# A change to a kernel

A Trainium2 kernel in raw Bass. Each change is traced through the code before it is run; then its result is given, and at the end why.

## The inputs

From the reference program:

~~~python
D_MODEL = 1024
BATCH = 1
SEQ = 256
DEPTH = 2
N_BRANCH = 4
MIX_W = D_MODEL // N_BRANCH
HEAD_DIM = 64
CONV_A_K = 31
NA_HEADS = MIX_W // HEAD_DIM
NA_ROWS = 8
NA_COLS = 16
GRID_W = 64
DIL_HEADS = MIX_W // HEAD_DIM
DIL_PAIRS = ((128, 1), (512, 4), (2048, 16))
SWA_Q_HEADS = MIX_W // HEAD_DIM
SWA_KV_HEADS = SWA_Q_HEADS // 2
SWA_WINDOW = 128
Q_BLOCK = 128
ROPE_THETA = 500000.0
ROPE_DIMS = HEAD_DIM // 4
D_FF = 2816
FFN_CONV_K = 3
EPS = 1e-6
NEG_INF = -1e30
IN_SIZES = (
    N_BRANCH * D_MODEL,
    2 * MIX_W,
    3 * NA_HEADS * HEAD_DIM,
    3 * DIL_HEADS * HEAD_DIM,
    SWA_Q_HEADS * HEAD_DIM,
    2 * SWA_KV_HEADS * HEAD_DIM,
)
N_IN = sum(IN_SIZES)
IN_SPLITS = [int(s) for s in np.cumsum(IN_SIZES)[:-1]]
DEPTH_2 = 1
CHUNK = 128
SSD_INNER = D_MODEL
SSD_HEADDIM = 64
SSD_HEADS = SSD_INNER // SSD_HEADDIM
SSD_GROUPS = 2
SSD_STATE = 128
SSD_CONV = 4
SSD_CONV_DIM = SSD_INNER + 2 * SSD_GROUPS * SSD_STATE
LRU_WIDTH = D_MODEL
LRU_BLOCKS = 4
def setup_inputs(seed=0):
    out = dict(first_inputs(seed))
    for name, value in second_inputs(seed + 1).items():
        if name != "x":
            out[name + "_2"] = value
    return out
def setup_inputs(seed=0):
    import zlib
    import numpy as np
    out = dict(_drawn_inputs(seed))
    spreads = {}
    factors = {'g_mix': 3.23,
     'gate_b': 8.0,
     'a_conv_b': 4.246,
     'a_ln_g': 3.628,
     'a_ln_b': 8.0,
     'na_qn': 8.0,
     'na_kn': 8.0,
     'na_rpb': 3.077,
     'dil_qn': 8.0,
     'dil_kn': 8.0,
     'swa_qn': 8.0,
     'swa_kn': 8.0,
     'swa_sink': 8.0,
     'ffn_conv_b': 4.457,
     'norm_mix_2': 3.556,
     'ssd_conv_b_2': 5.661,
     'ssd_norm_2': 29.068,
     'lru_conv_b_2': 8.386,
     'lru_b_a_2': 35.22,
     'lru_b_i_2': 50.322,
     'norm_ffn_2': 14.743,
     'ffn_conv_b_2': 21.062,
     'norm_final_2': 23.243,
     'ssd_d_2': 64.0}
    for name, (base, spread) in spreads.items():
        noise = np.random.default_rng([zlib.crc32(name.encode()), seed]).standard_normal(out[name].shape)
        drawn = base * np.exp(spread * noise) if base else spread * noise
        out[name] = __import__('jax').numpy.asarray(drawn.astype(out[name].dtype))
    for name, factor in factors.items():
        out[name] = (out[name] * factor).astype(out[name].dtype)
    return out
~~~

## The kernel

This version passes the check below. Parts that the changes do not touch are left out, as marked.

~~~python
from contextlib import ExitStack, contextmanager
import numpy as np
import concourse.bass as bass
from concourse import mybir
F32 = mybir.dt.float32
F32R = mybir.dt.float32r
ALU = mybir.AluOpType
ACT = mybir.ActivationFunctionType
AX = mybir.AxisListType.X
P = 128
T = 256
D = 1024
CH = D // P
# ... lines 14 to 16 left out
RING = 4
# ... lines 18 to 20 left out
QKT = 11
VT = 5
TAPS = 31
FF1 = 2816 // P
GROUP_UNITS = ((4, 5, 4), (5, 1, 4), (10, 1, 4), (15, 2, 2))
GROUP_TILES = (3, 4, 4)
GROUP_KEYS = ((2, 1), (1, 2), (0, 2))
GROUP_ROPE = ((1, 2), (3, 1), (0, 4))
GROUP_AT = (0, 3, 7)
# ... lines 30 to 35 stand in the diff
PAD1 = -UNITS1 % RING
REAL = DEPTH * UNITS1
SWA_TILE = 8
SPARE1, SPARE2 = (2, 3), (3, 0)
BRANCH_AT = (0, 1, 2, 4, 6, 8, 10, 12)
OUT_AT = (3, 5, 7, 9, 11, 13, 14, 15)
BRANCH_ORDER = [*BRANCH_AT[:LAG + 1]] + [k for c in range(CH - LAG - 1) for k in (OUT_AT[c], BRANCH_AT[c + LAG + 1])] + [*OUT_AT[CH - LAG - 1:]]
PIECES = [
# ... lines 44 to 52 left out
P1, NP1 = columns([("g_mix", CH), ("g_ffn", CH), ("gate_b", 4 * CH), ("conv_w", 2 * TAPS), ("conv_b", 2),
                   ("ln_g", 2), ("ln_b", 2), ("qk_g", QKT), ("sink", 4), ("ffn", 8 * FF1)])
# ... lines 55 to 68 left out
K1, NK1 = columns([("hstat", QKT * 2 * QKT), ("hsel", QKT * P), ("perm", P), ("cos", T), ("sin", T),
# ... lines 70 to 74 left out
        self.n, self.loops, self.n_loops, self.last = {}, [], 0, None
# ... lines 76 to 82 left out
    def skip(self, sem, k=1, role="wait"):
        self.n[(sem.name, role)] = self.n.get((sem.name, role), 0) + k * STEP.get(sem.name, 1)
    def next(self, sem, k=1, role="wait"):
        self.skip(sem, k, role)
        return self.value(sem, role)
    def inc(self, sem, k=1):
        self.skip(sem, k, "made")
        self.last = sem
        return k * STEP.get(sem.name, 1)
# ... lines 92 to 97 left out
        before = dict(self.n)
# ... lines 99 to 106 left out
def program(nc, t, per_trip, found, blocks=3):
    with ExitStack() as ctx:
# ... lines 109 to 115 left out
        w_hi = [sb(f"w_hi{s}", D, F32R) for s in range(RING)]
        w_lo = [sb(f"w_lo{s}", D, F32R) for s in range(RING)]
        both = sb("both", 2 * CH * T, F32R)
        h_hi, h_lo = (both, 0), (both, 1)
        y_hi, y_lo = sb("y_hi", 2 * CH * T, F32R), sb("y_lo", 2 * CH * T, F32R)
# ... lines 121 to 124 left out
        A1, NA1 = columns([("gates", 4 * CH * T), ("qk", QKT * T), ("v", 2 * VT * P), ("u", 2 * (T + TAPS - 1)),
# ... lines 126 to 137 left out
        psum = ctx.enter_context(nc.psum_tensor("psum", [P, 8 * 512], F32))
        def a1(name, lo, n):
            return arena[:, A1[name] + lo:A1[name] + lo + n]
# ... lines 141 to 156 left out
        def group_squares(g):
            heads = 2 * GROUP_TILES[g]
            return a1("gates", 16 * T, 1024).rearrange("p (r h d) -> p r h d", r=2, d=HD)[:, :, 0:heads]
        def group_tokens(g, half, lo, n):
            return a1("gates", 20 * T + g % 2 * 1024 + half * 512 + lo, n)
        def head_factors(buf, g):
            return buf[:, 0:4 * QKT].rearrange("p (r h) -> p r h", r=2)[:, :, 2 * GROUP_AT[g]:2 * (GROUP_AT[g] + GROUP_TILES[g])]
# ... lines 164 to 167 left out
        def bank(b, lo=0, n=512):
            return psum[:, b * 512 + lo:b * 512 + lo + n]
        def tok(buf, half, lo=0, n=D):
            return buf[:, half * D + lo:half * D + lo + n]
        def slot(s):
            return bank(4 + s, 0, T)
# ... lines 174 to 177 left out
        heads_sel = y_hi[0:HEADS, CH * T:CH * T + HEADS * P]
        acs_hi, acs_lo = f_hi[0:HEADS, 0:T], f_lo[0:HEADS, 0:T]
        def low_part(k):
            return bank(4 + k, T, T), a1("sc", k * T, T)
# ... lines 182 to 188 left out
        def chunk(buf, c, n=1):
            if isinstance(buf, tuple):
                return part_of(buf, c, 0, T)
            return buf[:, c * T:(c + n) * T] if isinstance(c, int) else buf[:, bass.ds(c * T, n * T)]
        raw_full = [signal(f"raw_full{s}", 16) for s in range(RING)]
        hi_ready, lo_ready = signal("hi_ready"), signal("lo_ready")
        unit_done = signal("unit_done")
        slot_free = signal("slot_free")
        act_free = signal("act_free")
# ... lines 198 to 202 left out
        vec, act_own = signal("vec"), signal("act_own")
# ... lines 204 to 244 left out
        def _(sp):
            d = Desk(sp, "sp", per_trip, found)
            sp.dma_start(common[:, :], t["common"]).then_inc(loaded, d.inc(loaded))
            for q in range(4):
                sp.dma_start(chunk(pre if q < 2 else arena, 2 * (q % 2), 2).rearrange("p (c t) -> p c t", c=2),
# ... lines 250 to 252 left out
            def load_group(at, u, s):
# ... lines 254 to 260 left out
                unit = t["units"][at + first:at + first + step * (n - 1) + 1:step, :, lo:lo + D // n].rearrange("u p c -> p u c")
                sp.dma_start(raw[s][:, :].rearrange("p (u c) -> p u c", u=n), unit).then_inc(raw_full[s], d.inc(raw_full[s]))
            def load(index, s):
                sp.wait_ge(hi_ready, d.next(hi_ready))
                sp.wait_ge(lo_ready, d.next(lo_ready))
                unit = t["units"][index] if isinstance(index, int) else t["units"][bass.ds(index, 1)].rearrange("a p c -> p (a c)")
                sp.dma_start(raw[s][:, :], unit).then_inc(raw_full[s], d.inc(raw_full[s]))
            for s in range(RING):
                load_group(0, RING + s, s)
            sp.dma_start(ck("cos", 0, NK1 - K1["cos"]), t["consts1"][:, K1["cos"]:]).then_inc(consts1_full, d.inc(consts1_full))
            for layer in range(DEPTH):
# ... lines 272 to 278 stand in the diff
                        load_group(at, u, s)
                    else:
                        load(at + order[u], s)
                first, end = layer * UNITS1 + len(order), (layer + 1) * UNITS1
                ahead = -first % RING
# ... lines 284 to 303 left out
        def _(pool):
            d = Desk(pool, "pool", per_trip, found)
            def low(s):
                pool.wait_ge(raw_full[s], d.next(raw_full[s]))
                pool.wait_ge(hi_ready, d.next(hi_ready))
                pool.wait_ge(unit_done, d.next(unit_done, 1, "slot"))
                pool.tensor_tensor(w_lo[s][:, 0:D // 2], raw[s][:, 0:D // 2], w_hi[s][:, 0:D // 2].bitcast(F32), ALU.subtract)
                pool.tensor_tensor(w_lo[s][:, D // 2:D], raw[s][:, D // 2:D], w_hi[s][:, D // 2:D].bitcast(F32), ALU.subtract)\
# ... lines 312 to 318 left out
        def _(act):
            d = Desk(act, "act", per_trip, found)
            units_hi = [0]
            def high(n=1):
                for _ in range(n):
                    if not d.loops and d.n.get((hi_ready.name, "made"), 0) >= total_units:
                        return
                    s = units_hi[0] % RING
                    units_hi[0] += 1
                    act.wait_ge(raw_full[s], d.next(raw_full[s]))
                    act.wait_ge(unit_done, d.next(unit_done, 1, "slot"))
                    act.activation(w_hi[s][:, :], raw[s][:, :], ACT.Copy).then_inc(hi_ready, d.inc(hi_ready))
            def root_mean_square(load):
                act.activation(small[:, 57:58], small[:, 60:61], ACT.Sqrt)
                for half in range(2):
# ... lines 334 to 340 left out
                    act.activation(small[:, 6 + half:7 + half], small[:, 9 + 2 * half:10 + 2 * half], ACT.Sqrt, scale=1.0 / D,
# ... lines 342 to 345 left out
                    act.activation(rows[:, half * P:(half + 1) * P], ident, ACT.Copy, scale=small[:, 4 + half:5 + half])\
                        .then_inc(diag_ready, d.inc(diag_ready))
            def norm(load, gain, ahead=0, new_params=False, beside=0):
# ... lines 349 to 352 left out
                for c in range(CH):
# ... lines 354 to 357 left out
                    act.activation(chunk(h_hi, c), turned_chunk(c), ACT.Copy, scale=prm[:, gain + c:gain + c + 1])\
# ... lines 359 to 361 left out
            def copy_low(k):
                src, dst = low_part(k)
                act.activation(dst, src, ACT.Copy).then_inc(low_out, d.inc(low_out))
            def late_norm(gain, spare, first):
# ... lines 366 to 371 left out
                for c in range(CH):
# ... lines 373 to 376 left out
                    act.activation(chunk(h_hi, c), raw_chunk(c, spare), ACT.Copy, scale=prm[:, gain + c:gain + c + 1])\
# ... lines 378 to 386 left out
                act.activation(small[:, 6:7], small[:, 0:1], ACT.Sqrt, scale=1.0 / D, bias=small[:, 60:61])
                act.activation(small[:, 7:8], small[:, 2:3], ACT.Sqrt, scale=1.0 / D, bias=small[:, 3:4])\
# ... lines 389 to 394 left out
                act.activation(rstd[:, :], bank(2, 0, T), ACT.Copy).then_inc(rows_ready, d.inc(rows_ready))
# ... lines 396 to 407 left out
            def turned_scores(h):
                act.wait_ge(pt_ready, d.next(pt_ready))
                act.activation(a1("pts", h * 512, 512), bank(2), ACT.Copy).then_inc(pts_ready, d.inc(pts_ready))
            def y_high(p):
                act.wait_ge(o_ready, d.next(o_ready))
                act.activation(chunk(y_hi, PIECES[p][4]), bank(3, T, T), ACT.Copy).then_inc(yhi_ready, d.inc(yhi_ready))
# ... lines 414 to 416 left out
            for layer in range(DEPTH):
# ... lines 418 to 423 left out
                act.activation(prm[:, P1["gate_b"]:P1["gate_b"] + 4 * CH], prm[:, P1["gate_b"]:P1["gate_b"] + 4 * CH], ACT.Copy, scale=0.5)\
                    .then_inc(act_own, d.inc(act_own))
                act.wait_ge(d.last, d.made(d.last))
                act.dma_start(a1("bias", 0, 4 * 2 * T), t["bias1"][layer])\
# ... lines 428 to 430 left out
                for k in range(2):
                    high()
                    act.wait_ge(unit_done, d.next(unit_done))
                    act.activation(a1("sg", k * T, T), slot(2 + k), ACT.Sigmoid).then_inc(sg_ready, d.inc(sg_ready))
                act.activation(small[:, 57:58], small[:, 60:61], ACT.Sqrt)
                def spread_gains():
                    act.wait_ge(gain_out, d.next(gain_out))
                    if layer == 0:
                        act.wait_ge(consts1_full, 16)
                        act.wait_ge(gain_out, d.next(gain_out))
                        act.activation(ck("hstat", 0, 4 * ROPE), bank(2, 6 * HD, 4 * ROPE), ACT.Copy).then_inc(act_own, d.inc(act_own))
                    for k, (first, step, n) in enumerate(((0, 3, 2), (4, 1, 2), (1, 5, 2), (7, 1, 2), (9, 1, 2), (2, 1, 1))):
                        rows_of_two = ck("hsel", 0, QKT * P).rearrange("p (t h d) -> p t h d", h=2, d=HD)[:, first:first + step * (n - 1) + 1:step]
                        row = bank(2, k * HD, HD).unsqueeze(1).unsqueeze(1).broadcast_to([P, n, 2, HD])
                        last = act.activation(rows_of_two, row, ACT.Copy, scale=1.0 if k % 2 else SCALE)
                    last.then_inc(gain_ready, d.inc(gain_ready))
                def squares(g):
                    act.wait_ge(unit_done, d.next(unit_done, 4))
                    for half in range(2):
                        act.activation(a1("gates", 16 * T + half * 512, GROUP_TILES[g] * P), group_bank(g, half)[:, 0:GROUP_TILES[g] * P], ACT.Square)\
                            .then_inc(qsq_ready, d.inc(qsq_ready))
                def roots(g):
                    act.wait_ge(qsum_ready, d.next(qsum_ready))
                    act.activation(head_factors(rows, g), head_factors(rows, g), ACT.Sqrt, scale=1.0 / HD, bias=small[:, 60:61])\
                        .then_inc(qsd_ready, d.inc(qsd_ready))
                def queries(g):
                    act.wait_ge(kn_ready, d.next(kn_ready))
                    for half in range(2):
                        lo, n = GROUP_KEYS[g]
                        tiles = slice(0, 4, 3) if lo == 1 else slice(0, 2) if lo else slice(2, 4)
                        last = act.activation(group_tokens(g, half, 0, 512).rearrange("p (t d) -> p t d", d=P)[:, tiles],
                                              group_bank(g, half).rearrange("p (t d) -> p t d", d=P)[:, tiles], ACT.Copy)
                        if GROUP_TILES[g] < 4:
                            last = act.activation(a1("v", (half * VT + VT - 1) * P, P), group_bank(g, half)[:, 3 * P:4 * P], ACT.Copy)
                    last.then_inc(act_free, d.inc(act_free, 2))
                def turned_tiles(b, j, n):
                    act.wait_ge(qt_ready, d.next(qt_ready))
                    act.activation(a1("qk", j * T, n * T), bank(b, 0, n * T), ACT.Copy).then_inc(qk_ready, d.inc(qk_ready))
# ... lines 469 to 483 left out
                for half in range(2):
                    last = act.activation(a1("v", half * VT * P, 4 * P), group_bank(3, half), ACT.Copy)
                last.then_inc(act_free, d.inc(act_free, 2))
                high()
                exps(0, 0)
                turned_tiles(2, GROUP_AT[2], 2)
                gate_tiles = [0]
# ... lines 491 to 498 stand in the diff
                turned_tiles(2, GROUP_AT[2] + 2, 2)
                for p in range(len(PIECES)):
                    more = p + 1 < len(PIECES)
                    high()
                    if p == LN_AT + 1:
                        act.wait_ge(hf_ready, d.next(hf_ready))
                        act.activation(a1("sg", 0, 2 * T), a1("conv", 0, 2 * T), ACT.Square).then_inc(sq_ready, d.inc(sq_ready))
                    if p == LN_AT + 2:
                        act.wait_ge(var_ready, d.next(var_ready))
                        act.activation(rows[:, :], bank(3, 0, T), ACT.Copy).then_inc(var_out, d.inc(var_out))
                    if not more:
                        act.activation(rows[:, :], rows[:, :], ACT.Sqrt, bias=small[:, 60:61]).then_inc(sd_ready, d.inc(sd_ready))
                        act.activation(small[:, 61:62], small[:, 60:61], ACT.Silu)
                    gate()
                    high()
                    turned_scores(0)
                    gate()
                    high()
                    turned_scores(1)
                    gate()
                    high()
                    if more:
                        exps(p + 1, 0)
                    else:
                        for k in range(2):
                            act.wait_ge(hf_ready, d.next(hf_ready))
                            act.activation(a1("sg", k * T, T), a1("conv", k * T, T), ACT.Silu,
                                           bias=prm[:, P1["ln_b"] + k:P1["ln_b"] + k + 1]).then_inc(act_own, d.inc(act_own))
                        act.wait_ge(d.last, d.made(d.last))
                        act.activation(chunk(y_hi, 0, 2), a1("sg", 0, 2 * T), ACT.Copy).then_inc(yhi_ready, d.inc(yhi_ready))
                    y_high(p)
                    gate()
# ... lines 531 to 539 stand in the diff
                        act.wait_ge(mixf_ready, d.next(mixf_ready))
                        act.activation(f_hi[:, b * T + k * n:b * T + (k + 1) * n], home[:, k * n:(k + 1) * n], ACT.Copy)\
# ... lines 542 to 555 stand in the diff
                    copy_low(k)
                def middle(j, b, k):
                    act.wait_ge(sum_ready, d.next(sum_ready))
                    cols = P1["ffn"] + 4 * k
                    at = (lambda o: prm[:, bass.ds(j * 8 + (cols + o), 1)])
                    act.activation(pre[:, (2 * b + k) * T:(2 * b + k + 1) * T], slot(2 * b + k), ACT.Identity,
                                   scale=at(1), bias=at(3)).then_inc(pre_ready, d.inc(pre_ready))
# ... lines 563 to 610 left out
            def next_slot():
                slots[0] += 1
                return (slots[0] - 1) % RING
            def take():
                high()
                act.wait_ge(unit_done, d.next(unit_done))
                return next_slot()
            def middle_tap(dst, tap, bias):
                s = take()
                act.wait_ge(init, 1)
                act.activation(dst, slot(s), ACT.Identity, scale=tap, bias=bias)\
                    .then_inc(pre_ready, d.inc(pre_ready))
            def parts_high(buf, c, src, n=1):
                act.activation(chunk(y_hi, buf * CH + c, n), src, ACT.Copy).then_inc(yhi2_ready, d.inc(yhi2_ready))
# ... lines 625 to 628 left out
            act.activation(p2("b_a", 0, 2 * CH), p2("b_a", 0, 2 * CH), ACT.Copy, scale=0.5).then_inc(act_own, d.inc(act_own))
# ... lines 630 to 635 left out
            act.activation(a2("dt", 0, T, HEADS), slot(s)[0:HEADS, :], ACT.Identity, bias=p2("dt_bias", 0, 1, HEADS))\
# ... lines 637 to 641 left out
            act.activation(small[0:HEADS, 58:59], small[0:HEADS, 58:59], ACT.Copy, scale=-1.0).then_inc(act_own, d.inc(act_own))
# ... lines 643 to 645 left out
            for c in range(SSD_T):
# ... lines 647 to 655 left out
                if c == 10:
                    act.wait_ge(cum_ready, d.next(cum_ready))
                    act.wait_ge(act_own, d.made(act_own))
                    act.activation(a2("dt", T, T, HEADS), bank(2, 0, T)[0:HEADS, :], ACT.Copy, scale=small[0:HEADS, 58:59])\
                        .then_inc(acs_ready, d.inc(acs_ready))
            act.wait_ge(soft_out, d.next(soft_out))
            for k, factor in enumerate((-4.0, 4.0)):
                act.activation(small[:, 24 + CH * k:32 + CH * k], small[:, 16:24], ACT.Copy, scale=factor).then_inc(act_own, d.inc(act_own))
            xbc_silu(SSD_T - 1)
            def decays(b):
                act.wait_ge(conv_done, d.next(conv_done))
                act.wait_ge(act_own, d.made(act_own))
                for c in (2 * b, 2 * b + 1):
                    last = act.activation(a2("xb", c * T, T), a2("r", c * T, T), ACT.Exp, scale=small[:, 24 + c:25 + c], bias=small[:, 24 + c:25 + c])
                last.then_inc(a_ready, d.inc(a_ready))
                for c in (2 * b, 2 * b + 1):
                    last = act.activation(a2("r", c * T, T), a2("r", c * T, T), ACT.Tanh, scale=small[:, 32 + c:33 + c], bias=small[:, 32 + c:33 + c])
                last.then_inc(at_ready, d.inc(at_ready))
            for b in range(4):
                for k in range(4):
# ... lines 676 to 680 left out
                    act.activation(a2(name, c * T, T), slot(next_slot()), ACT.Tanh, scale=0.5, bias=p2(bias, c))\
                        .then_inc(act_free, d.inc(act_free))
# ... lines 683 to 687 left out
            act.activation(acs_hi, a2("dt", T, T, HEADS), ACT.Copy).then_inc(acs_hi_ready, d.inc(acs_hi_ready))
# ... lines 689 to 701 left out
            def gated_branch():
                with d.loop(CH // RING * 2) as _:
                    for k in range(2):
                        act.activation(chunk(pre, k), slot(take()), ACT.Sigmoid).then_inc(act_out, d.inc(act_out))
# ... lines 706 to 708 left out
            for c in range(CH + 2):
                if c < CH:
                    act.activation(a2("merged", c * T, T), slot(take()), ACT.Gelu_apprx_tanh).then_inc(act_free, d.inc(act_free))
# ... lines 712 to 714 left out
                if c in (4, 5):
                    half = slice((c - 4) * D, (c - 3) * D)
                    act.activation(heads_sel[:, half], c2("sel", 0, HEADS * P, HEADS)[:, half], ACT.Copy).then_inc(sel_ready, d.inc(sel_ready))
# ... lines 718 to 725 left out
            for c in range(CH):
                act.activation(chunk(pre, (c + 2) % RING), slot(take()), ACT.Silu).then_inc(act_free, d.inc(act_free))
# ... lines 728 to 738 left out
            def gate_high(c):
                act.activation(a2("xdt", c * T, T), slot(take()), ACT.Silu).then_inc(act_free, d.inc(act_free))
# ... lines 741 to 755 left out
            for c in range(CH):
# ... lines 757 to 761 left out
                act.activation(chunk(pre, c % 2), slot(s), ACT.Sigmoid).then_inc(act_out, d.inc(act_out))
# ... lines 763 to 767 left out
                for y in RET_PARTS[c]:
                    act.wait_ge(prod_ready, d.next(prod_ready))
                    act.activation(chunk(y_hi, y), ar("y", y * T, T), ACT.Copy).then_inc(yhi2_ready, d.inc(yhi2_ready))
# ... lines 771 to 774 left out
            for c in range(CH):
                act.activation(chunk(pre, c % 2), slot(take()), ACT.Sigmoid).then_inc(act_out, d.inc(act_out))
# ... lines 777 to 841 left out
        def _(pe):
            d = Desk(pe, "pe", per_trip, found)
            n_units, n_slots = [0], [0]
            def next_slot():
                s = n_slots[0] % RING
                n_slots[0] += 1
                return s
            def mm3(out, hi, lo, r_hi, r_lo, start, stop, **kw):
                pe.matmul(out, hi, r_hi, start=start, stop=False, **kw)
                pe.matmul(out, lo, r_hi, start=False, stop=False, **kw)
                return pe.matmul(out, hi, r_lo, start=False, stop=stop, **kw)
            def blocks_of(w, k):
                return w[:, k * P:(k + 1) * P]
            def unit():
                s = n_units[0] % RING
                n_units[0] += 1
                pe.wait_ge(lo_ready, d.next(lo_ready))
                return s
# ... lines 860 to 988 left out
            def feed_forward(n):
                pair = []
                for _ in range(2):
                    pair.append((unit(), next_slot()))
                    pe.wait_ge(slot_free, d.next(slot_free))
                for c in range(CH):
                    pe.wait_ge(hlo_ready, d.next(hlo_ready))
                    for s, k in pair:
                        pe.matmul(bank(4 + k), blocks_of(w_hi[s], c), both[:, 2 * c * T:2 * (c + 1) * T], start=(c == 0), stop=False, skip_group_check=True)
                        last = pe.matmul(slot(k), blocks_of(w_lo[s], c), chunk(h_hi, c), start=False, stop=(c == CH - 1), skip_group_check=True)
# ... lines 999 to 1032 left out
            for layer in range(DEPTH):
                turn_norm()
                linear_unit(h_hi, h_lo, hlo_ready)
                for _ in range(3):
                    linear_unit(h_hi, h_lo)
                def group_unit(g, part):
                    s = unit()
                    if part == 0:
                        free = slot_free if g < 2 else act_free
                        pe.wait_ge(free, d.next(free, 2))
                        next_slot(), next_slot()
                    for half in range(2):
                        for c in range(2):
                            at = 2 * part + c, half * P, P
                            n = GROUP_UNITS[g][2]
                            hi, lo = (w[s].rearrange("p (u c x) -> p c u x", u=n, c=2)[:, c] for w in (w_hi, w_lo))
                            last = mm3(group_bank(g, half).rearrange("p (u x) -> p u x", u=n), part_of(h_hi, *at), part_of(h_lo, *at), hi, lo,
# ... lines 1050 to 1056 left out
                def fill():
                    linear_unit(h_hi, h_lo, free=act_free)
# ... lines 1059 to 1078 left out
                pe.wait_ge(act_free, d.value(act_free, "wait", -1))
                turn_tiles(2, (0, 1), 2)
                fill()
                pe.wait_ge(qk_ready, d.next(qk_ready))
                turn_tiles(2, (2, 3), 2)
                for p in range(len(PIECES)):
                    more = p + 1 < len(PIECES)
                    fill()
# ... lines 1087 to 1089 left out
                    fill()
                    pe.wait_ge(pts_ready, d.next(pts_ready))
                    turn_scores(p, 1)
                    if more:
                        scores(p + 1)
                    fill()
# ... lines 1096 to 1100 left out
                    if p == LN_AT + 1:
                        pe.wait_ge(hf_ready, d.next(hf_ready))
                    if p == LN_AT + 2:
                        pe.wait_ge(var_out, d.next(var_out))
# ... lines 1105 to 1111 stand in the diff
                    if p == LN_AT:
                        for k in range(2):
                            last = pe.matmul(bank(3, 0, T), ones256, a1("conv", k * T, T), start=(k == 0), stop=(k == 1))
                        last.then_inc(mean_ready, d.inc(mean_ready))
                    if p == LN_AT + 1:
                        pe.wait_ge(sq_ready, d.next(sq_ready))
# ... lines 1118 to 1124 stand in the diff
                def branch_unit(free):
                    s = unit()
                    pe.wait_ge(free, d.next(free, 2))
                    pair = [next_slot(), next_slot()]
                    for n in range(NG1):
                        o = bank(4 + pair[n // 2], n % 2 * T, T)
                        for c in (2 * n, 2 * n + 1):
                            last = mm3(o, blocks_of(w_hi[s], c), blocks_of(w_lo[s], c), chunk(y_hi, c), chunk(y_lo, c),
                                       c == 2 * n, c == 2 * n + 1)
                    last.then_inc(unit_done, d.inc(unit_done))
                def out_unit(c):
                    s = unit()
# ... lines 1137 to 1149 stand in the diff
            turn_norm()
            linear_unit(h_hi, h_lo, hlo_ready)
            for _ in range(3):
                linear_unit(h_hi, h_lo)
            def linear_units(n, src_hi=h_hi, src_lo=h_lo):
# ... lines 1155 to 1161 left out
            for _ in range(CH - RING + 1):
                linear_unit(h_hi, h_lo)
            for c in range(SSD_T):
                linear_unit(h_hi, h_lo, free=None if c == 3 else slot_free)
# ... lines 1166 to 1175 left out
            y1_hi, y1_lo = y_hi[:, CH * T:2 * CH * T], y_lo[:, CH * T:2 * CH * T]
# ... lines 1177 to 1179 left out
            for b in range(4):
                s = unit()
                for k in range(4):
                    o = slot(next_slot())
                    free = act_free if b and k < 3 else slot_free
                    pe.wait_ge(free, d.next(free))
                    for c in range(2):
                        last = mm3(o, blocks_of(w_hi[s], 2 * k + c), blocks_of(w_lo[s], 2 * k + c),
                                   chunk(y1_hi, 2 * b + c), chunk(y1_lo, 2 * b + c), c == 0, c == 1)
# ... lines 1189 to 1198 left out
                linear_unit(h_hi, h_lo, free=act_free)
            linear_unit(h_hi, h_lo, free=act_free)
            linear_unit(h_hi, h_lo, free=act_free)
# ... lines 1202 to 1208 left out
            linear_unit(h_hi, h_lo, free=act_free)
            linear_unit(h_hi, h_lo)
            def gated_branch(free=slot_free):
                linear_unit(h_hi, h_lo, free=free)
                pe.wait_ge(ylo2_ready, d.next(ylo2_ready, CH))
                linear_unit(y_hi, y_lo, free=free)
                linear_unit(h_hi, h_lo, free=free)
                linear_unit(y_hi, y_lo, free=free)
                with d.loop((CH - 2) // 2) as _:
                    for _ in range(2):
                        linear_unit(h_hi, h_lo)
                        linear_unit(y_hi, y_lo)
            for c in range(CH):
                linear_unit(h_hi, h_lo, free=slot_free if c < RING else act_free)
            gated_branch(act_free)
# ... lines 1224 to 1243 left out
            for k in range(CH + 1):
# ... lines 1245 to 1250 left out
                if k == CH:
                    linear_unit(h_hi, h_lo)
# ... lines 1253 to 1261 left out
            for c in range(CH):
                if c:
                    linear_unit(h_hi, h_lo, free=slot_free if c < RING else act_free)
# ... lines 1265 to 1340 left out
        def _(dve):
# ... lines 1342 to 1373 left out
            def add_low(k):
                dve.wait_ge(low_out, d.next(low_out))
                dve.tensor_tensor(slot(k), slot(k), low_part(k)[1], ALU.add).then_inc(vec, d.inc(vec))
            def scale_sum(k):
                dve.tensor_tensor(slot(k), slot(k), rstd[:, :], ALU.mult).then_inc(sum_ready, d.inc(sum_ready))
# ... lines 1379 to 1392 left out
            def late_norm(gain, spare):
                def h_low(c):
                    dve.wait_ge(hhi_ready, d.next(hhi_ready))
                    dve.scalar_tensor_tensor(chunk(h_lo, c), raw_chunk(c, spare), prm[:, gain + c:gain + c + 1], chunk(h_hi, c).bitcast(F32), ALU.mult, ALU.subtract)\
# ... lines 1397 to 1413 left out
            def product(b, up, gate, homes, freed):
                n = T // len(homes)
                pieces = [(home[:, k * n:(k + 1) * n], slice(k * n, (k + 1) * n)) for k, home in enumerate(homes)]
                for here, part in pieces:
                    dve.tensor_tensor(here, up[:, part], gate[:, part], ALU.mult).then_inc(mixf_ready, d.inc(mixf_ready))
                for here, part in pieces:
                    dve.wait_ge(fhi_ready, d.next(fhi_ready))
                    dve.tensor_tensor(chunk(f_lo, b)[:, part], here, chunk(f_hi, b)[:, part].bitcast(F32), ALU.subtract)\
# ... lines 1422 to 1425 left out
            def tap(i):
                for k in range(2):
                    u = a1("u", k * (T + TAPS - 1) + i, T)
# ... lines 1429 to 1435 left out
                    dve.scalar_tensor_tensor(a1("conv", k * T, T) if last else bank(3, k * T, T), u, prm[:, w:w + 1], bank(3, k * T, T), ALU.mult, ALU.add)\
                        .then_inc(conv_ready if last and k else vec, d.inc(conv_ready if last and k else vec))
            def softmax_scores(p):
                q_tile = PIECES[p][0]
                for h in range(2):
                    c = 16 * (p % 2) + 8 * h
                    if p < 2:
                        bias = a1("bias", (2 * p + h) * 512, 512)
# ... lines 1444 to 1446 left out
                    for r in range(2):
                        at = r * 2 * QKT + 2 * TILE_AT[q_tile] + h
# ... lines 1449 to 1460 left out
            def weights(p, h):
# ... lines 1462 to 1469 left out
                dve.tensor_tensor(a1("sc", (2 * (p % 2) + h) * 512, 512).rearrange("p (r k) -> p r k", r=2), bank(h).rearrange("p (r k) -> p r k", r=2),
                                  small[:, c + 4:c + 6].to_broadcast([P, 2, T]), ALU.mult).then_inc(sc_ready, d.inc(sc_ready))
            def y_low(p):
                dve.wait_ge(yhi_ready, d.next(yhi_ready))
                cy = PIECES[p][4]
                dve.tensor_tensor(chunk(y_lo, cy), bank(3, T, T), chunk(y_hi, cy).bitcast(F32), ALU.subtract)\
                    .then_inc(ylo_ready, d.inc(ylo_ready))
            dve.memset(zero[:, :].bitcast(F32), 0.0).then_inc(vec, d.inc(vec))
            dve.memset(a1("u", 0, 2 * (T + TAPS - 1)), 0.0).then_inc(vec, d.inc(vec))
# ... lines 1479 to 1491 left out
            for layer in range(DEPTH):
                norm(P1["g_mix"], new_params=True)
                for k in range(2):
                    dve.wait_ge(sg_ready, d.next(sg_ready))
                    lo = k * (T + TAPS - 1) + TAPS // 2
# ... lines 1497 to 1503 stand in the diff
                        i = next(taps, None)
                        if i is not None:
                            tap(i)
                def gained(g):
# ... lines 1508 to 1513 left out
                def rope(g):
# ... lines 1515 to 1517 left out
                    other = [a1("pts", half * 8 * ROPE, heads * ROPE).rearrange("p (h d) -> p h d", d=ROPE) for half in range(2)]
# ... lines 1519 to 1559 left out
                for p in range(len(PIECES)):
                    if p + 1 < len(PIECES):
                        softmax_scores(p + 1)
                    else:
# ... lines 1564 to 1566 left out
                        for k in range(2):
                            dve.scalar_tensor_tensor(a1("conv", k * T, T), a1("conv", k * T, T), prm[:, P1["ln_g"] + k:P1["ln_g"] + k + 1], rstd[:, :], ALU.mult, ALU.mult)\
# ... lines 1569 to 1571 left out
                    else:
                        dve.wait_ge(yhi_ready, d.next(yhi_ready))
                        dve.tensor_tensor(chunk(y_lo, 0, 2), a1("sg", 0, 2 * T), chunk(y_hi, 0, 2).bitcast(F32), ALU.subtract)\
                            .then_inc(ylo_ready, d.inc(ylo_ready))
                    y_low(p)
                    if p + 1 < len(PIECES):
                        weights(p + 1, 1)
                    if p == LN_AT:
                        dve.wait_ge(mean_ready, d.next(mean_ready))
# ... lines 1581 to 1590 stand in the diff
                    dve.scalar_tensor_tensor(part, gat[:, 0:512], 1.0, one, ALU.add, ALU.mult).then_inc(vec, d.inc(vec))
                    dve.scalar_tensor_tensor(two, gat[:, 512:1024], 1.0, two, ALU.add, ALU.mult).then_inc(vec, d.inc(vec))
                    dve.wait_ge(d.last, d.made(d.last))
                    dve.tensor_tensor(part[:, T:2 * T], two[:, T:2 * T], part[:, T:2 * T], ALU.add).then_inc(vec, d.inc(vec))
                    dve.tensor_tensor(two[:, 0:T], two[:, 0:T], part[:, 0:T], ALU.add).then_inc(vec, d.inc(vec))
                    dve.wait_ge(d.last, d.made(d.last))
                    dve.tensor_tensor(two[:, 0:T], two[:, 0:T], part[:, T:2 * T], ALU.add).then_inc(mixf_ready, d.inc(mixf_ready))
                    dve.wait_ge(fhi_ready, d.next(fhi_ready))
                    dve.scalar_tensor_tensor(chunk(y_lo, CH + c), two[:, 0:T], 0.5, chunk(y_hi, CH + c).bitcast(F32), ALU.mult, ALU.subtract)\
                        .then_inc(flo_ready, d.inc(flo_ready))
# ... lines 1601 to 1608 stand in the diff
                late_norm(P1["g_ffn"], SPARE1)
                def ffn(j, b, first=False, last=False):
                    at = (lambda k, o: prm[:, bass.ds(j * 8 + (P1["ffn"] + 4 * k + o), 1)])
                    buf = [pre[:, (2 * b + k) * T:(2 * b + k + 1) * T] for k in range(2)]
                    up = 2 * b + 1
                    here = bank(3, 0, T) if first else low_part(up)[0]
                    def first_tap(k):
                        dve.wait_ge(pre_ready, d.next(pre_ready))
                        dve.scalar_tensor_tensor(buf[k][:, 1:T], slot(2 * b + k)[:, 0:T - 1], at(k, 0), buf[k][:, 1:T], ALU.mult, ALU.add)\
                            .then_inc(vec, d.inc(vec))
                    def last_tap(k, dst, done):
                        dve.scalar_tensor_tensor(dst[:, 0:T - 1], slot(2 * b + k)[:, 1:T], at(k, 2), buf[k][:, 0:T - 1], ALU.mult, ALU.add)\
# ... lines 1621 to 1660 left out
            def next_slot():
                slots[0] += 1
                return (slots[0] - 1) % RING
            def take():
                dve.wait_ge(unit_done, d.next(unit_done))
                return next_slot()
            def shifted_taps(dst, s, name, c, per, taps, final):
                dve.wait_ge(pre_ready, d.next(pre_ready))
                for k in range(1, taps):
                    if k > 1:
                        dve.wait_ge(d.last, d.made(d.last))
                    dve.scalar_tensor_tensor(dst[:, k:T], slot(s)[:, 0:T - k], p2(name, c * per + (taps - 1 - k)), dst[:, k:T], ALU.mult, ALU.add)\
# ... lines 1673 to 1709 left out
            def parts_low(buf, c, src, n=1):
                dve.wait_ge(yhi2_ready, d.next(yhi2_ready))
                dve.tensor_tensor(chunk(y_lo, buf * CH + c, n), src, chunk(y_hi, buf * CH + c, n).bitcast(F32), ALU.subtract)\
# ... lines 1713 to 1721 left out
            next_slot()
# ... lines 1723 to 1740 left out
            for b in range(4):
                dve.wait_ge(act_free, d.next(act_free, 4))
# ... lines 1743 to 1745 left out
                two = 2 * b * T, 2 * T
# ... lines 1747 to 1756 left out
                dve.tensor_copy(a2("qk", b * T, T), slot(s)).then_inc(slot_free, d.inc(slot_free))
                dve.wait_ge(a_ready, d.next(a_ready))
                dve.tensor_tensor(bank(2 + b % 2), a2("xb", *two), a2("xb", *two), ALU.mult).then_inc(vec, d.inc(vec))
# ... lines 1760 to 1763 left out
            for q in range(4):
                s = take()
                dve.tensor_copy(a2("qk", (RING + q) * T, T), slot(s)).then_inc(slot_free, d.inc(slot_free))
# ... lines 1767 to 1781 left out
            for c in range(CH):
                d.skip(unit_done)
                next_slot()
                dve.wait_ge(act_free, d.next(act_free))
# ... lines 1786 to 1825 left out
            for c in range(CH):
                d.skip(unit_done)
                next_slot()
                dve.wait_ge(act_free, d.next(act_free))
# ... lines 1830 to 1843 left out
            for h in range(RET_H):
# ... lines 1845 to 1847 left out
                dve.wait_ge(act_free, d.next(act_free, 2))
# ... lines 1849 to 2047 left out
def block2_layout(a):
    w = a["w_in_2"][0]
    o = np.cumsum([0, 1024, 1536, 16, 1024, 1024, 512, 512, 1024, 1024, 3072])
    z, xbc, dt, ly, lx, qk, v, g, gates = (cols(w, np.arange(lo, hi)) for lo, hi in (
# ... lines 2052 to 2103 left out
~~~

## The check

Each version is built for the chip and then run in the instruction-level simulator with its race detector on. The run must end, and the outputs must be finite and agree with the reference within bounds. A version can fail by a data race, a semaphore race, a deadlock, NaN or inf, wrong values, a read of memory that it has not written, or a refusal by the build. The simulator fills memory that was never written with NaN and refuses most reads of bytes that still belong to an earlier tile. The race detector takes semaphore waits and drains, with what follows from them, as order. Queue order serves between TensorE's matmuls and transposes, except in the row-tile case below; on another engine it does not order a compute instruction's write after an earlier compute instruction's read, whatever the distance. It also counts as data races, when nothing orders them, two engines on one PSUM bank and 32-partition quadrant, reads included; two matmuls from different row tiles of one tiling mode into one bank and quadrant; and two Pool instructions in which different Q7 cores both read or both write the same 16 partitions, the cores being counted from each operand's start partition. A wait on an engine's compute instruction covers its earlier compute instructions. Most reads of SBUF or PSUM bytes last written under another tensor's name are refused, padding included.

## Change 1, to the kernel above

~~~diff
--- before.py
+++ after.py
@@ -30,6 +30,7 @@
 TILE_AT = {0: 0, 5: 1, 10: 2, 1: 3, 2: 4, 3: 5, 4: 6, 6: 7, 7: 8, 8: 9, 9: 10}
 LAG = 3
 LN_AT = 2
+LATE_GATES = 2
 SCALE = 0.125
 UNITS1 = 4 + QKT + VT + 4 * CH + 2 * CH + 3 * FF1
 UNITS_BEFORE = 4 + QKT + VT
@@ -272,7 +273,8 @@
                 at = layer * (UNITS1 + PAD1)
                 mixed = UNITS_BEFORE + 4 * CH
                 done = 0 if layer else 2 * RING
-                order = list(range(mixed)) + [mixed + k for k in BRANCH_ORDER]
+                branches = [mixed + k for k in BRANCH_ORDER]
+                order = list(range(mixed - 2)) + branches[:2] + [mixed - 2, branches[2], mixed - 1] + branches[3:]
                 for u in range(done, len(order)):
                     s = (layer * UNITS1 + u) % RING
                     if RING <= u < UNITS_BEFORE:
@@ -491,8 +493,9 @@
                 def gate():
                     g = gate_tiles[0]
                     gate_tiles[0] += 1
+                    late = g - 4 * CH + LATE_GATES
                     act.wait_ge(unit_done, d.next(unit_done))
-                    act.activation(a1("gates", g * T, T), slot((UNITS_BEFORE + g) % RING), ACT.Tanh, scale=0.5,
+                    act.activation(a1("gates", g * T, T), slot((UNITS_BEFORE + g) % RING) if late < 0 else bank(late, 0, T), ACT.Tanh, scale=0.5,
                                    bias=prm[:, P1["gate_b"] + g:P1["gate_b"] + g + 1]).then_inc(act_free, d.inc(act_free))
                 gate()
                 exps(0, 1)
@@ -531,9 +534,7 @@
                     high()
                     if more:
                         exps(p + 1, 1)
-                    gate()
-                high()
-                gate()
+                        gate()
                 def feed_high(b, *homes):
                     n = T // len(homes)
                     for k, home in enumerate(homes):
@@ -542,14 +543,26 @@
                             .then_inc(fhi_ready, d.inc(fhi_ready))
                 def mixed_high(c):
                     act.wait_ge(mixf_ready, d.next(mixf_ready))
-                    act.activation(chunk(y_hi, CH + c), bank(5 + 2 * (c % 2), 0, T), ACT.Copy, scale=0.5)\
+                    act.activation(chunk(y_hi, CH + c), bank(7 - 2 * (c % 2), 0, T), ACT.Copy, scale=0.5)\
                         .then_inc(fhi_ready, d.inc(fhi_ready))
+                mixed_high(0)
                 high()
-                for c in range(CH):
-                    high(1 if c < 4 else 2)
+                d.skip(unit_done, 2)
+                gate()
+                high()
+                mixed_high(1)
+                high()
+                mixed_high(2)
+                d.skip(unit_done)
+                gate()
+                high(2)
+                mixed_high(3)
+                high()
+                for c in range(4, CH):
+                    high(2)
                     mixed_high(c)
                 high(2)
-                d.skip(unit_done, 2 * CH)
+                d.skip(unit_done, 2 * CH - 3)
                 late_norm(P1["g_ffn"], SPARE1, (0, 1))
                 def taken_low(k):
                     act.wait_ge(unit_done, d.next(unit_done))
@@ -1105,7 +1118,8 @@
                     pe.wait_ge(pts_ready, d.next(pts_ready))
                     attend(p)
                     fill()
-                    fill()
+                    if more:
+                        fill()
                     if p in (LN_AT, LN_AT + 1):
                         pe.wait_ge(yhi_ready, d.value(yhi_ready, "wait", -1))
                         pe.wait_ge(ylo_ready, d.value(ylo_ready, "wait", -1))
@@ -1118,7 +1132,6 @@
                         for k in range(2):
                             last = pe.matmul(bank(3, 0, T), ones256, a1("sg", k * T, T), start=(k == 0), stop=(k == 1))
                         last.then_inc(var_ready, d.inc(var_ready))
-                fill()
                 d.skip(hf_ready, 2)
                 pe.wait_ge(yhi_ready, d.next(yhi_ready, 2))
                 pe.wait_ge(ylo_ready, d.next(ylo_ready, 2))
@@ -1137,13 +1150,22 @@
                     pe.wait_ge(flo_ready, d.next(flo_ready))
                     token_rows(s, y_hi, y_lo, CH + c, 0, first=(c == 0))
                     token_rows(s, y_hi, y_lo, CH + c, 1, first=(c == 0)).then_inc(unit_done, d.inc(unit_done))
+                def late_gate(b):
+                    s = unit()
+                    for c in range(CH):
+                        last = mm3(bank(b, 0, T), blocks_of(w_hi[s], c), blocks_of(w_lo[s], c), chunk(h_hi, c), chunk(h_lo, c), c == 0, c == CH - 1)
+                    last.then_inc(unit_done, d.inc(unit_done))
                 for c in range(LAG + 1):
                     branch_unit(act_free if c < 2 else slot_free)
+                    if c in (1, 2):
+                        late_gate(c - 1)
+                pe.wait_ge(act_free, d.next(act_free, LATE_GATES))
                 for c in range(LAG + 1, CH):
                     out_unit(c - LAG - 1)
                     branch_unit(slot_free)
                 for c in range(CH - LAG - 1, CH - 2):
                     out_unit(c)
+                next_slot(), next_slot()
                 last_two_turning(y_hi, y_lo, 2 * CH - 2, flo_ready)
                 feed_forward(FF1 - 2)
                 last_two(f_hi, f_lo, 0, flo_ready)
@@ -1497,7 +1519,7 @@
                     dve.tensor_tensor(a1("u", lo, T), slot(k), a1("sg", k * T, T), ALU.mult)\
                         .then_inc(slot_free if k else vec, d.inc(slot_free if k else vec, RING if k else 1))
                 dve.wait_ge(slot_free, d.made(slot_free))
-                d.skip(unit_done, RING + QKT + VT + 4 * CH)
+                d.skip(unit_done, RING + QKT + VT + 4 * CH - LATE_GATES)
                 taps = iter(range(TAPS))
                 def conv_taps(n):
                     for _ in range(n):
@@ -1581,10 +1603,10 @@
                         for k in range(2):
                             dve.tensor_tensor(a1("conv", k * T, T), a1("conv", k * T, T), bank(3, 0, T), ALU.subtract)\
                                 .then_inc(hf_ready if k else vec, d.inc(hf_ready if k else vec))
-                dve.wait_ge(act_free, d.next(act_free, 8 + 4 * CH))
+                dve.wait_ge(act_free, d.next(act_free, 8 + 4 * CH - LATE_GATES))
                 def mix(c):
                     b = c % 2
-                    one, two = bank(4 + 2 * b), bank(5 + 2 * b)
+                    one, two = bank(6 - 2 * b), bank(7 - 2 * b)
                     gat = a1("gates", c * 4 * T, 4 * T)
                     part = a1("sc", b * 512, 512)
                     dve.wait_ge(unit_done, d.next(unit_done))
@@ -1601,8 +1623,10 @@
                     dve.wait_ge(d.last, d.made(d.last))
                     dve.sem_inc(slot_free, d.inc(slot_free, 2))
                 for c in range(CH):
+                    if c == CH - 1:
+                        dve.wait_ge(act_free, d.next(act_free, LATE_GATES))
                     mix(c)
-                    if LAG <= c < CH - 1:
+                    if c in (1, 2) or LAG <= c < CH - 1:
                         d.skip(unit_done, 1)
                 d.skip(unit_done, LAG - 1)
                 d.skip(unit_done, 1)
~~~

### Trace

1. The diff, hunk by hunk.
 - `LATE_GATES = 2`.
 - SP: the unit order becomes units 0..49, two branches, unit 50, a branch, unit 51, then the rest.
 - `gate()`: tiles 30 and 31 read `bank(0)` and `bank(1)` instead of a slot.
 - ACT: the last piece loses one `gate()`, and the trailing `high(); gate()` goes.
 - ACT: `mixed_high` reads bank 7 or 5. The mixing section is written out with two gates and with skips of `unit_done`.
 - PE: one `fill()` is conditional and another is removed. `late_gate` is added, with one `act_free` wait and two `next_slot()` calls.
 - DVE: the skip of `unit_done` and the wait on `act_free` are each smaller by 2. `mix` swaps its bank pairs, a wait comes before `mix(7)`, and skips follow `mix(1)` and `mix(2)`.

2. Weight order. `UNITS_BEFORE` = 4+11+5 = 20, so `mixed` = 52. `BRANCH_ORDER` starts with four branches, then alternates out and branch. The new positions are b0=50, b1=51, gate 30=52, b2=53, gate 31=54, b3=55, o0=56, b4=57, up to b7=63 and o4..o7=64..67. The length is 50+2+1+1+1+13 = 68, as before. PE issues `branch_unit` 0 and 1, `late_gate(0)`, `branch_unit` 2, `late_gate(1)`, `branch_unit` 3, then out and branch in turn. This is the same sequence. In layer 0 the loop starts at 8, where the order is still the identity.

3. Gate count. Each piece had five ACT gates and five PE fills, with one before the loop and one after. For 32 tiles that makes six pieces. Now it is 1+5*5+4 = 30 on both engines, and two late ones follow. `late = g - 32 + 2` gives 0 for g=30 and 1 for g=31, matching `late_gate(c - 1)` for c=1 and 2.

4. Slots. Gate g sits in slot g%4. After 30 gates the PE pointer is at 2, so `branch_unit(0)` takes slots 2 and 3 (banks 6, 7) and `branch_unit(1)` takes 0 and 1 (banks 4, 5). DVE has `one, two = bank(6 - 2 * b), bank(7 - 2 * b)`, which gives 6, 7 and then 4, 5. ACT has `bank(7 - 2 * (c % 2), 0, T)`, which gives 7 and then 5. Eight pairs leave the pointer at 2, and the two `next_slot()` calls return it to 0, its old value.

5. Does PE overwrite an undrained gate? The thirty gate units wait for `act_free` up to gate 25. `branch_unit(0)` adds two (gates 26, 27, slots 2 and 3) and `branch_unit(1)` adds two (gates 28, 29, slots 0 and 1). These are exactly the slots they write. Branch 2 waits for `slot_free` from `mix(0)`, the same pair, and branch 3 for `mix(1)`. The later `pe.wait_ge(act_free, d.next(act_free, LATE_GATES))` brings the total to the old one.

6. Are banks 0 and 1 free for `late_gate`? They held the last piece's scores. The last readers are ACT's exps and then the DVE product in `weights`, which increments `sc_ready`. `turn_scores(p, 1)` needs that product, and PE issued it before. Its wait is in left-out lines, but the data dependency was already there. The next writer is `out_unit(0)` through `token_rows`, and PE waits for the `act_free` of gates 30 and 31 before it. No other group is open in either bank. By the Trainium skill's PSUM page, `first_mm` clears the bits of the bank, and each late group starts with `c == 0`, so its sum is right.

7. `unit_done` on ACT. After gate 29 the count is 50. `skip 2` and one wait give 53, which is unit 52 (gate 30). `skip 1` and one wait give 55, unit 54 (gate 31). Then 13 are skipped, giving 68. The old sum was 52+16 = 68.
 DVE: the base falls to 50. The mixes wait for 51 and 52, skip one, 54, skip one, 56, then skip o0 and wait for 58. These are b0..b4. The total is unchanged, because two extra skips offset the smaller base.

8. Can `high()` fall behind and deadlock? With H conversions after the loop's last `high()`, the old section made 1+1+4+8+2 = 16 more. The new one makes 1+1+1+2+1+8+2 = 16. After `mixed_high(3)` both stand at H+6. Gate 30 needs unit 52 converted, so H+1 >= 53. The setup of H is partly left out. The old end count H+16 had to cover units 66 and 67 before `late_norm`, whose input they make, which points to H >= 52 unless left-out lines convert more there. H=54 fits a lookahead of four.
 With H=54, `high()` after `mixed_high(0)` waits for unit 50. The one after gate 30 waits for unit 51, the next for 52, `high(2)` for 53 and 54, and the one after `mixed_high(3)` for 55. All of these are finished or need nothing later from ACT.

9. Does `mixed_high(0)` before gate 30 make a cycle? `mix(0)` waits for `act_free` 8+30, with gates up to 29 issued before. It also waits for unit 50, which needs the y parts, and ACT has already issued those. Unit 52 follows branch 1, which needs only gates 28 and 29. `mixed_high(2)` needs b2, which needs the `slot_free` of `mix(0)`; that comes after the `fhi_ready` of `mixed_high(0)`. Gate 31 needs unit 54, just behind b2. No cycle appears.

10. Who reads gates 30 and 31? `mix(c)` reads tiles 4c..4c+3, so only `mix(7)` does, and `if c == CH - 1` adds the missing two to the wait. ACT issues both gates before `mixed_high(3)`, so DVE cannot block there.

11. Operands of `late_gate`: it reads `h_hi` and `h_lo`, which `late_norm` rewrites only after turning in `last_two_turning`, later on PE. Branch results go to `y_hi`/`y_lo`, upper halves, which are separate tensors.

12. Banks after the mixing. The last user of banks 4 and 5 is now `mix(7)`, where it was `mix(6)`. `feed_forward` takes slots 0 and 1 with single `slot_free` waits that `mix(6)` alone could satisfy. Is there a race? `last_two_turning` comes first and needs `flo_ready` of c=7, the last DVE instruction of `mix(7)` to read `two`. It comes after `fhi_ready` of ACT's read of bank 5. A wait on it covers the earlier DVE reads, so banks 4 and 5 are free even if the count lags. Its body is left out, but the full output rows need chunk 7 before any turning. The `slot_free` total stays 16.

13. Weighing. The counts of units, slots, `act_free`, `unit_done` and conversions all balance. The riskiest access is the late gate's write to banks 0 and 1 between scores and output rows. The score product already needed by `turn_scores` closes it on one side and `pe.wait_ge(act_free, d.next(act_free, LATE_GATES))` on the other. The conversion lead in step 8 and the hidden body in step 12 leave a small remainder of doubt. The forecast is a pass.

Verdict before the run: it passes the check (chance of passing: 86 in 100).

### Result

The version passed the check. It also gave the right result on a Trainium2 chip.

## Why change 1 passed

A near version failed with a data race:

~~~text
PsumBankConflict: PSUM bank conflict (core 0): PE WRITE(psum) and the earlier DVE READ(psum) both use PSUM bank 4, partitions 0-31, and nothing orders them: the earlier instruction is DVE instruction #224 and engine PE is only synchronized with DVE instructions through #223.
[cut]
~~~

From that version to this one:

~~~diff
--- before.py
+++ after.py
@@ -1160,5 +1160,4 @@
                     if c in (1, 2):
                         late_gate(c - 1)
-                next_slot(), next_slot()
                 pe.wait_ge(act_free, d.next(act_free, LATE_GATES))
                 for c in range(LAG + 1, CH):
@@ -1167,4 +1166,5 @@
                 for c in range(CH - LAG - 1, CH - 2):
                     out_unit(c)
+                next_slot(), next_slot()
                 last_two_turning(y_hi, y_lo, 2 * CH - 2, flo_ready)
                 feed_forward(FF1 - 2)
~~~

The easiest thing to break was the match between PE's slot pointer and the fixed banks of `mix`. Thirty gates leave the pointer at 2, so even branches go to banks 6 and 7 and odd ones to 4 and 5. DVE names the same banks with `bank(6 - 2 * b), bank(7 - 2 * b)`, ACT with `bank(7 - 2 * (c % 2), 0, T)`. `next_slot(), next_slot()` after the last `branch_unit` restores pointer 0 only once all eight pairs are placed.

The near version made that correction after `branch_unit(3)`. Then `branch_unit(4)` writes banks 4 and 5, while `mix(3)` still uses them. It is the fifth branch unit, and the first two waited on `act_free`, so its wait on `slot_free` takes the third pair of increments since the mixing began and `mix(2)` satisfies it, and `mix(2)` released banks 6 and 7. The message reports a PE write and an earlier DVE read on bank 4 with no order. The pair is likely `branch_unit(4)` against a read in `mix(3)`; the message gives only #224.

The rule is the PSUM page's: engines must be ordered per bank and quadrant. The counts come from the code: a count of free slots that is short of the full total protects only if both sides rotate alike. On a chip the near version was not run.

The trace in hindsight. The forecast was right. Step 4 decided it, with step 5 for the waits: pointer 2 after thirty gates, and again 2 after eight pairs, matches the banks of DVE and ACT. This statement is false. Step 8: "After `mixed_high(3)` both stand at H+6"; the new code has made 1+1+1+2 = 5 conversions there and reaches H+6 only with the following `high()`. That is still enough for unit 55 when H is at least 52. Step 8's H and step 12's body of `last_two_turning` rested on left-out lines, as did step 6's wait inside `turn_scores`. The pass settles that no deadlock or detected race arises from them; the chip run gave the right result.

To carry over. When a change alters how many units pass through a rotating set of PSUM banks, follow the producer's pointer to every consumer that names banks by a fixed formula, and place any pointer correction after the last producer that those formulas cover.
